# A change to a kernel

A Trainium2 kernel in raw Bass. Each change is traced through the code before it is run; then its result is given, and at the end why.

## The inputs

From the reference program:

~~~python
D_MODEL = 1024
BATCH = 1
SEQ = 256
DEPTH = 1
N_HEADS = 8
HEAD_DIM = 64
ATTN_WIDTH = N_HEADS * HEAD_DIM
MOBA_BLOCK = 256
MOBA_TOPK = 3
MOBA_Q_CHUNK = 64
POOL_WINDOWS = (2, 4, 8, 16)
POOL_GROUPS = len(POOL_WINDOWS)
POOL_WIDTH = D_MODEL // 2
POOL_GROUP_WIDTH = POOL_WIDTH // POOL_GROUPS
N_BRANCHES = 2
IN_WIDTH = 3 * ATTN_WIDTH + POOL_WIDTH + N_BRANCHES * D_MODEL
REL_BUCKETS = 32
REL_MAX_DIST = 128
N_EXPERT_GROUPS = 4
EXPERTS_PER_GROUP = 8
N_EXPERTS = N_EXPERT_GROUPS * EXPERTS_PER_GROUP
EXPERT_TOPK = 2
D_EXPERT = D_MODEL // 2
N_MOD = 6
EPS = 1e-6
NEG_INF = -1e30
DEPTH_2 = 2
HGRN_WIDTH = D_MODEL // 4
HGRN_HEADS = HGRN_WIDTH // HEAD_DIM
HGRN_CHUNK = 64
FOURIER_WIDTH = D_MODEL // 4
FOURIER_GROUPS = FOURIER_WIDTH // HEAD_DIM
ATTN_WIDTH_2 = D_MODEL // 2
ATTN_HEADS = ATTN_WIDTH_2 // HEAD_DIM
MIX_WIDTH = HGRN_WIDTH + FOURIER_WIDTH + ATTN_WIDTH_2
DILATED_PATTERNS = ((128, 1), (512, 4), (2048, 16))
ROPE_THETA = 10000.0
D_FF = 4 * D_MODEL
def setup_inputs(seed=0):
    out = dict(first_inputs(seed))
    for name, value in second_inputs(seed + 1).items():
        if name != "x":
            out[name + "_2"] = value
    return out
def setup_inputs(seed=0):
    import zlib
    import numpy as np
    out = dict(_drawn_inputs(seed))
    spreads = {}
    factors = {'norm1_g': 3.507,
     'b_gate': 8.0,
     'rel_bias': 2.692,
     'b_router_group': 8.0,
     'b_router_expert': 6.841,
     'attn_norm_w_2': 3.903,
     'hgrn_lower_bounds_2': 4.699,
     'final_norm_w_2': 2.698}
    for name, (base, spread) in spreads.items():
        noise = np.random.default_rng([zlib.crc32(name.encode()), seed]).standard_normal(out[name].shape)
        drawn = base * np.exp(spread * noise) if base else spread * noise
        out[name] = jnp.asarray(drawn.astype(out[name].dtype))
    for name, factor in factors.items():
        out[name] = (out[name] * factor).astype(out[name].dtype)
    return out
~~~

## The kernel

This version passes the check below. Parts that the changes do not touch are left out, as marked.

~~~python
import concourse.bass as bass
import concourse.mybir as mybir
import numpy as np
from concourse.alu_op_type import AluOpType as ALU
F32 = mybir.dt.float32
I32 = mybir.dt.int32
ACT = mybir.ActivationFunctionType
AX = mybir.AxisListType
P = 128
D = 1024
S = 256
KC = D // P
ST = S // P
HEADS, DH = 8, 64
# ... lines 15 to 17 left out
BUCKETS = 32
GROUPS, PER_GROUP = 4, 8
NE = GROUPS * PER_GROUP
SLOTS = 64
# ... lines 22 to 33 left out
TILE = 2048
# ... lines 35 to 39 left out
PRM = {}
# ... lines 41 to 118 left out
T_EXP = T_ADA + T_IN + T_BRANCH + T_OUT
# ... lines 120 to 146 left out
    slot, use, before, last, uses = [], [], [], {}, {}
# ... lines 148 to 155 left out
SEMS = ("x_in prm_in prm_late memory_set cst_in late_in tab_in pool_in row_out bias_in mask_in slots_in result_out slots_freed modulated "
# ... lines 157 to 159 left out
        "mix_half o_half col_a col_b x_kept last_up last_down pick_ready pickw_ready gathered x_dve gy_act gy_dve "
# ... lines 161 to 165 left out
class Count:
    def __init__(self, sem):
        self.sem, self.n = sem, 0
    def up(self, ins):
        ins.then_inc(self.sem, 1)
        self.n += 1
        return ins
class Use:
    def __init__(self, n, use, ap):
        self.n, self.use, self.ap = n, use, ap
class G:
    def __init__(self, nc, ctx, dram, out):
# ... lines 178 to 183 left out
        self.step = Count(self.s["dve_step"])
# ... lines 185 to 203 left out
        self.bank = [ctx.enter_context(nc.psum_tensor(f"bank{i}", [P, 512], F32)) for i in range(8)]
# ... lines 205 to 215 left out
    def c(self, name, a=0, n=None):
        lo, hi = CST[name]
        if name == "hmask":
            return self.pool_a[:, a:a + n]
        return self.cst[:, lo + a:(lo + a + n) if n is not None else hi]
    def take(self, e, key, n=None):
# ... lines 222 to 224 left out
        u = self.at[key] = Use(n, self.fills[n], self.bank[n][:, :])
# ... lines 226 to 250 left out
    def after(self, e):
        if self.step.n:
            e.wait_ge(self.step.sem, self.step.n)
# ... lines 254 to 256 left out
        self.add, self.causal, self.out, self.pbuf, self.ptbuf = add, causal, out, pbuf, ptbuf
# ... lines 258 to 262 left out
def memory(g):
# ... lines 264 to 274 left out
    g.v3, g.u3 = (t[:, :].rearrange("p (s f) -> p s f", s=ST) for t in (v, u))
# ... lines 276 to 286 left out
    g.mod = g.area("mod", 48)
# ... lines 288 to 295 left out
    g.rt = {n: g.area("rt_" + n, ST * NE) for n in ("comb", "sel", "one", "tmp", "picked", "over")}
    g.rt_g, g.rt_goh = g.area("rt_g", ST * GROUPS), g.area("rt_goh", ST * GROUPS)
# ... lines 298 to 313 left out
    g.a_s = g.area("a_s", EC * 2 * SLOTS)
# ... lines 315 to 317 left out
    x_all = g.area("x_all", KC * 2 * S)[:, :]
    g.x_all = x_all.rearrange("p (t k) -> p k t", k=KC)
    assert g.top <= k_off
    g.top = v_off
    g.pick, g.pickw = (g.area(n, ST * 2 * SLOTS) for n in ("pick", "pickw"))
# ... lines 323 to 327 left out
    g.ring += [x_all[:, 2 * KC * P:4 * KC * P], g.x_t]
# ... lines 329 to 333 left out
    g.h_tok = g.h_t[:, :].rearrange("p (s d) -> p s d", s=ST)
# ... lines 335 to 372 left out
def first_attention(g):
# ... lines 374 to 384 left out
    return Attn("a", 0, g.q3, g.k3, g.v3, add, True, g.att, g.pbuf, g.ptbuf, qk_ready, v_ready, first_score)
# ... lines 386 to 426 left out
def sp_program(sp, g):
# ... lines 428 to 430 left out
    for after, n in SPARE_AFTER.items():
        order.insert(order.index(after) + 1, T_EXP + FIRST_TILES[n])
# ... lines 433 to 438 left out
    for n in range(EARLY, PAIRS * 12, 2):
        halved = LAST_HALVES.get(n)
        first = slice(0, D if halved else TILE)
        for t in (T_EXP + n, T_EXP + n + 1):
            slot_free(sp, g, t)
            sp.dma_start(g.ring[SLOT[t]][:, first], w[t][:, first]).then_inc(g.slot_filled[SLOT[t]], 16)
# ... lines 445 to 452 left out
    with sp.If(most > CAP):
        with sp.Fori(0, PAIRS) as i:
            for ex in range(2):
                sp.wait_ge(g.s["over_done"], i * 2 + (ex + 1))
                for n in range(T_EXPERT):
                    t = T_EXP + 4 * (n // 2) + 2 * (n % 2) + ex
                    sp.dma_start(g.ring[n][:, :], w[bass.ds(i * 12 + t, 1)].rearrange("a p f -> (a p) f")).then_inc(g.s["over_filled"], 16)
# ... lines 460 to 467 left out
def pe_norm_added(e, g, n):
# ... lines 469 to 472 left out
    for k in range(last + 1):
        ins = e.matmul(u.ap[:, 0:S], g.c("ones"), sq[:, k, :], start=k == 0, stop=k == last)
    g.last(u, ins)
def pe_norm_first(e, g):
    u = g.take(e, ("ss", 0))
    for k in range(KC):
        e.wait_ge(g.s["squares"], k // 2 + 1)
        ins = e.matmul(u.ap[:, 0:S], g.c("ones"), g.sq[:, k, :], start=k == 0, stop=k == KC - 1)
    g.last(u, ins)
def pe_norm_last(e, g):
    u = g.take(e, ("ss", 6))
    for k in (0, KC - 2, KC - 1):
# ... lines 485 to 488 left out
        ins = e.matmul(u.ap[:, 0:S], g.c("ones"), g.sq2[:, k, :], start=k == 0, stop=k == KC - 1)
    g.last(u, ins)
def pe_norm_two(e, g):
    u = g.take(e, ("ss", 2))
    for n, sq in enumerate((g.sq2, g.sq3)):
        e.wait_ge(g.s["two_added"], n + 1)
        ins = e.matmul(u.ap[:, n * S:(n + 1) * S], g.c("ones"), sq[:, 0, :], start=True, stop=True)
# ... lines 496 to 498 left out
def pe_chunk(e, g, key, w, j, width, kc, acts, ready, bank=None):
    u = g.take(e, key, bank)
    for k in range(kc):
        ready(k)
        ins = e.matmul(u.ap[:, 0:S], w[:, k * width + j * P:k * width + (j + 1) * P], acts[:, k, :], start=k == 0, stop=k == kc - 1)
# ... lines 504 to 507 left out
    for tt in range(ST):
# ... lines 509 to 530 left out
def pe_mix(e, g, A, c):
# ... lines 532 to 536 left out
    for kt in range(ST):
        for j in range(2):
            pt, hd, lo = A.ptbuf[(2 * c + j) % 4], 2 * c + j, DH * j
            to, of = (0, S) if kt == 0 else (S - w, w)
            ins = e.matmul(u.ap[lo:lo + DH, to:S], A.v[:, kt, hd * DH:(hd + 1) * DH], pt[:, kt * S:kt * S + of], start=kt == 0, stop=kt == 1)
# ... lines 542 to 551 left out
def pe_unread(e, g, n):
    e.wait_ge(g.s["memory_set"], 1)
    twice = g.c("ones").unsqueeze(1).to_broadcast([P, 2, P])
    for i in range(n):
        e.matmul(g.bank[5][:, 0:S].rearrange("p (n t) -> p n t", n=2), g.c("ones"), twice, start=True, stop=True)
def pe_first(e, g, A):
    for half in range(2):
        u = g.take(e, ("c", half), 6 + half)
        if half == 0:
            e.wait_ge(g.s["memory_set"], 1)
            e.wait_ge(g.s["c_in"], 16)
        g.last(u, e.matmul(u.ap, g.c("ones")[0:1, :], g.cact[0:1, half * 512:(half + 1) * 512], start=True, stop=True))
# ... lines 564 to 614 left out
        for tt in range(ST):
# ... lines 616 to 620 left out
    g.last(u, e.matmul(u.ap[:, 0:36], g.c("ones"), g.shift_sum, start=True, stop=True))
# ... lines 622 to 645 left out
    for tt in range(ST):
        u = g.take(e, ("z", tt), 4 + tt) if k == 0 else g.at["z", tt]
        ins = e.matmul(u.ap[:, 0:36], g.xs[:, k, tt * P:(tt + 1) * P], g.p("w_router", k * 36, 36), start=k == 0, stop=k == KC - 1)
# ... lines 649 to 652 left out
def pe_turn_tokens(e, g, n, bank):
    u = g.take(e, ("h_tok", n), bank)
    for j in range(4):
        k, tt = 4 * (n % 2) + j, n // 2
        e.wait_ge(g.s["h_scaled"], KC + k + 1)
        ins = e.transpose(u.ap[:, j * P:(j + 1) * P], g.xs[:, k, tt * P:(tt + 1) * P], g.c("ident"))
    g.last(u, ins)
def pe_keep_busy(e, g, n):
    u = g.take(e, ("unread",), 6)
    e.wait_ge(g.s["h_scaled"], 2 * KC)
    four = g.c("ones").unsqueeze(1).to_broadcast([P, 4, P])
    for i in range(n):
        ins = e.matmul(u.ap[:, 0:512].rearrange("p (n t) -> p n t", n=4), g.c("ones"), four, start=True, stop=True)
    g.last(u, ins)
def pe_route(e, g):
# ... lines 668 to 673 left out
    for tt in range(ST):
        ins = e.matmul(u.ap[:, tt:tt + 1], g.sq[:, 0, tt * P:(tt + 1) * P], g.c("ones", 0, 1), start=tt == 0, stop=True, skip_group_check=True)
# ... lines 676 to 680 left out
    tri, ones = g.slot_cst[:, 0:P], g.c("ones")
    u = g.take(e, ("rank",), 2)
    e.wait_ge(g.s["slots_in"], 16)
    e.wait_ge(g.s["picked"], 1)
    e.matmul(u.ap[:, 0:2 * NE], tri, g.rt["picked"][:, :], start=True, stop=False)
    e.wait_ge(g.s["summed"], 1)
    e.wait_ge(g.s["memory_set"], 2)
    e.matmul(u.ap[:, 0:NE], ones, g.before_0, start=False, stop=False)
    e.matmul(u.ap[:, NE:2 * NE], ones, g.through_0, start=False, stop=False)
    g.last(u, e.matmul(u.ap[:, 0:2 * NE], ones, g.before_1.unsqueeze(1).to_broadcast([P, ST, NE]), start=False, stop=True))
    u = g.take(e, ("count",), 3)
    for n, (a, b) in enumerate(((g.before_0, g.before_1), (g.through_0, g.through_1))):
# ... lines 693 to 698 stand in the diff
            ins = e.matmul(g.bank[bank + k // 4][:, (k % 4) * P:(k % 4 + 1) * P], g.h_tok[:, tt, k * P:(k + 1) * P],
                           g.pick[:, tt * P:(tt + 1) * P], start=tt == 0, stop=tt == 1)
        if k % 4 == 3:
            ins.then_inc(g.s["gathered"], 1)
def pe_columns(e, g, tile, bank, blocks, stat, first, last, at=None):
    halved = LAST_HALVES.get(tile - T_EXP)
    pair = [g.filled(e, tile + ex) for ex in range(2)]
    for m in at or range(blocks):
        if halved and m == 2:
            e.wait_ge(g.s[halved], 32)
        for ex in range(2):
            ins = e.matmul(g.bank[bank][ex * SLOTS:(ex + 1) * SLOTS, :], stat(m, ex),
                           pair[ex][:, m * 512:(m + 1) * 512], start=first and m == 0, stop=last and m == blocks - 1)
            if m == blocks - 1:
                ins.then_inc(g.s["col_b" if ex else "col_a"], 1)
def pe_scatter(e, g, p, half, at=range(4)):
    gy, put = g.gy, g.put
    e.wait_ge(g.s["gy_dve" if half else "gy_act"], p + 1)
    for oc in range(4 * half + at[0], 4 * half + at[-1] + 1):
        ins = e.matmul(g.bank[4 + oc // 2][:, (oc % 2) * S:(oc % 2 + 1) * S], gy[:, oc * P:(oc + 1) * P], put[:, :],
                       start=p == oc % 2 == 0, stop=False, skip_group_check=True)
        if p == PAIRS - 1 and oc % 2 == 1:
            ins.then_inc(g.s["last_scattered"], 1)
def pe_experts(e, g):
    s = g.s
    assert g.owed == 0
    for n in range(4, 8):
        g.idle(e, n)
# ... lines 727 to 733 stand in the diff
        tile, b = T_EXP + 12 * p, 2 * (p % 2)
# ... lines 735 to 744 stand in the diff
        for half in range(2):
            pe_columns(e, g, tile + 4 + 2 * half, b + 1, 4, x(half), half == 0, half == 1)
        if p:
            pe_scatter(e, g, p - 1, 1, (0, 1))
        if p == PAIRS - 1:
            break
        e.wait_ge(s["act_ready"], p + 1)
        for f in range(EC):
            ins = e.transpose(g.bank[b][:, f * P:(f + 1) * P], g.act[:, f * P:(f + 1) * P], g.c("ident"))
# ... lines 754 to 757 left out
        for tt in range(ST):
            ins = e.transpose(g.bank[b + 1][:, tt * P:(tt + 1) * P], g.pickw[:, tt * P:(tt + 1) * P], g.c("ident"))
# ... lines 760 to 762 left out
        if p < CHUNKS - 1:
            e.wait_ge(s["pick_ready"], p + 2)
            pe_gather(e, g, 2 - b)
        e.wait_ge(s["put_ready"], p + 1)
        pe_columns(e, g, tile + 10, b + 1, EC, a, True, True)
    for half in range(2):
        e.wait_ge(s["act_ready"], PAIRS + half)
        for f in range(2 * half, 2 * half + 2):
            ins = e.transpose(g.bank[b + 1 if half else 2 - b][:, f * P:(f + 1) * P], g.act[:, f * P:(f + 1) * P], g.c("ident"))
        ins.then_inc(s["act_turned"], 1)
        if not half:
            pe_scatter(e, g, PAIRS - 2, 1, (2, 3))
    e.wait_ge(s["pickw_ready"], PAIRS)
    for tt in range(ST):
        ins = e.transpose(g.bank[3 - b][:, tt * P:(tt + 1) * P], g.pickw[:, tt * P:(tt + 1) * P], g.c("ident"))
    ins.then_inc(s["put_turned"], 1)
    for half in range(2):
        e.wait_ge(s["a_copied"], PAIRS + half)
        pe_columns(e, g, tile + 8, b, EC, a, True, True, (2 * half, 2 * half + 1))
# ... lines 782 to 787 left out
def pe_over(e, g):
    e.wait_ge(g.s["most_known"], 1)
    most = e.value_load(g.most[0:1, 0:1])
    g.over_from = e.bass.cur_bb
    e.br_cond(most > CAP, "pe_over_all", "pe_layers")
    e.bass.switch_bb("pe_layers")
def pe_over_all(e, g):
# ... lines 795 to 797 left out
    for n in range(4):
        for j in range(4):
            k, tt = 2 * n + j // 2, j % 2
            ins = e.transpose(g.bank[n][:, j * P:(j + 1) * P], g.h_tok[:, tt, k * P:(k + 1) * P], g.c("ident"))
        ins.then_inc(s["over_ready"], 1)
    e.wait_ge(s["over_h"], KC)
    with e.Fori(0, NE) as i:
        e.wait_ge(s["over_diag"], i * 2 + 2)
        for tt in range(ST):
            ins = e.matmul(g.bank[0][:, tt * P:(tt + 1) * P], g.c("ones"), g.over_dg[:, tt * P:(tt + 1) * P], start=True, stop=True)
# ... lines 808 to 810 left out
        for fc in range(EC):
            if fc >= 2:
                e.wait_ge(s["over_a"], i * 4 + (fc - 1))
            for which in range(2):
                b = g.bank[(fc % 2) * 2 + which]
# ... lines 816 to 820 left out
        for oc in range(KC):
            for k in range(EC):
                c = k * 512 + (oc % 4) * P
                ins = e.matmul(g.bank[4 + oc // 2][:, (oc % 2) * S:(oc % 2 + 1) * S], g.ring[4 + oc // 4][:, c:c + P], g.over_act[:, k, :],
# ... lines 825 to 827 left out
def pe_layer(e, g, l):
# ... lines 829 to 872 left out
        ins = e.matmul(u.ap[:, c * S:(c + 1) * S], g.c("headones"), g.tmp4[:, c, :], start=True, stop=True)
# ... lines 874 to 876 left out
    for c in range(2):
        u = g.take(e, ("four", l, c))
# ... lines 879 to 912 left out
    for j in range(2):
        w = g.filled(e, layer_tile(l, 16 + j))
        for jj in range(2):
            oc = 2 * j + jj
            pe_chunk(e, g, ("up", l, oc), w, jj, 256, KC, g.xw, raw(1))
# ... lines 918 to 937 left out
def pe_seven(e, g, l, i):
# ... lines 939 to 951 left out
    def product(u, at, a, act, first):
        for k in range(4):
            ins = e.matmul(u.ap[:, at * P:(at + 1) * P], a[:, k, :], act[:, k, :], start=k == 0 and (of == 1 or (b == 0 and first)),
# ... lines 955 to 964 left out
    ins = product(x, 1, a12, b21, False)
    if b == of - 1:
        g.last(x, ins)
    ins = product(y, 3, a22, t4, False)
# ... lines 969 to 971 left out
def pe_hgrn(e, g, l, dr, c):
# ... lines 973 to 989 left out
    for tt in range(ST):
        us = [g.take(e, ("lv", l, dr, c, tt, j)) for j in range(2)]
        for lv in range(NM):
            for j in range(2):
                lo = DH * j
                for b in range(2):
                    t = slice(tt * P + HB * b, tt * P + HB * b + HB)
# ... lines 997 to 1003 left out
def pe_hgrn_out(e, g, l):
# ... lines 1005 to 1010 left out
    for c in range(2):
        u = g.take(e, ("o", l, c))
        for tt in range(ST):
            for far in range(2):
                for j in range(2):
                    lo, hd = DH * j, 2 * c + j
                    v = slice(hd * DH, (hd + 1) * DH)
# ... lines 1018 to 1067 left out
def pe_out_first(e, g, l, out):
# ... lines 1069 to 1071 left out
    for jj in range(2):
        for k in range(4):
            if k < 2:
                e.wait_ge(g.s["hg_ready"], l + 1)
            else:
                g.evac(e, "four", l, k - 2)
# ... lines 1078 to 1080 left out
def pe_program(e, g):
# ... lines 1082 to 1091 left out
    with e.bass.body("pe_over_all", parent=g.over_from, valid_engines=[e.engine]):
        pe_over_all(e, g)
    e.bass.switch_bb("pe_end")
# ... lines 1095 to 1102 left out
def act_attention_step(e, g, A, c):
# ... lines 1104 to 1108 left out
    if 1 <= c <= 4:
        for j in range(2):
# ... lines 1111 to 1114 left out
            g.read((A.name, "t", c - 1, j), e.copy(A.ptbuf[(2 * (c - 1) + j) % 4][:, 0:w], ps[:, 0:w]))
    if 2 <= c <= 5:
        ps = g.full(e, A.name, "m", c - 2)
        e.wait_ge(g.s["mix_half"], A.base // 4 + c - 1)
        g.read((A.name, "m", c - 2), e.copy(A.out[:, c - 2, :], ps[:, 0:S]))
def act_first(e, g, A):
# ... lines 1121 to 1123 left out
    first = PRM["b_gate"][0]
    e.dma_start(g.cact[0:1, :], g.dram["c"]).then_inc(s["c_in"], 16)
    e.dma_start(g.prm[:, 0:first], g.dram["prm"][:, 0:first]).then_inc(s["prm_in"], 16)
    for n, src in enumerate((g.dram["tab"][0:BUCKETS, :], g.dram["tab"][BUCKETS:BUCKETS + 1, :].to_broadcast([HEADS, NB_ROW]), g.dram["rel"])):
        to = (g.tab[0:BUCKETS, :], g.tab_neg[0:HEADS, :], g.rb[0:BUCKETS, :])[n]
        e.dma_start(to, src).then_inc(s["tab_in"], 16)
    e.wait_ge(s["memory_set"], 1)
    e.activation(g.small[:, 46:47], g.c("ones", 0, 1), ACT.Silu)
    for half in range(2):
        ps = g.full(e, "c", half)
        if half == 0:
            g.full(e, "c", 1)
        g.read(("c", half), e.activation(g.cact[:, half * 512:(half + 1) * 512], ps, ACT.Silu))
# ... lines 1137 to 1139 left out
    e.activation(g.small[:, 47:48], g.c("ones", 0, 1), ACT.Sqrt)
    act_root(e, g, 0, g.rs, g.scr)
    for k in range(KC):
# ... lines 1143 to 1145 left out
        e.activation(g.h[:, k, :], g.h[:, k, :], ACT.Identity, scale=g.sc1[:, k:k + 1], bias=g.mod[:, k:k + 1]).then_inc(s["h_shifted"], 1)
    e.dma_start(g.cst[:, P:early], g.dram["cst"][:, P:early]).then_inc(s["cst_in"], 16)
    e.dma_start(g.posi[:, :], g.dram["pos"].to_broadcast([P, S])).then_inc(s["cst_in"], 16)
    e.dma_start(g.prm[:, first:], g.dram["prm"][:, first:]).then_inc(s["prm_late"], 16)
    e.dma_start(g.pool_a[:, :], g.dram["cst"][:, a0:a1]).then_inc(s["pool_in"], 16)
    for oc in range(8):
        ps = g.full(e, "qk", oc)
        g.read(("qk", oc), e.copy((g.q3 if oc < 4 else g.k3)[:, oc % 4, :], ps[:, 0:S]))
# ... lines 1154 to 1168 left out
    for gr in range(4):
        ps = g.full(e, "dif", gr)
        g.read(("dif", gr), e.copy(g.pbuf[gr], ps[:, 0:S]))
# ... lines 1172 to 1174 left out
    e.activation(g.small[:, 44:45], g.c("ones", 0, 1), ACT.Sqrt)
    for k in range(KC):
        g.evac(e, "out", k)
        e.activation(g.sq[:, k, :], g.x[:, k, :], ACT.Square).then_inc(s["squares"], 1)
    g.evac(e, "ss", 1)
    e.activation(g.rms, g.rms, ACT.Sqrt).then_inc(s["root"], 1)
def act_place(e, g, p):
    s = g.s
    to = {ex: g.x_s[:, :, ex * SLOTS:(ex + 1) * SLOTS] for ex in range(2)}
# ... lines 1184 to 1199 stand in the diff
def act_experts(e, g):
    s = g.s
    act_place(e, g, 0)
    for p in range(PAIRS):
        b = 2 * (p % 2)
        for n in ("col_a", "col_b"):
            e.wait_ge(s[n], 6 * p + 2)
        if p:
            e.wait_ge(s["act_turned"], p)
        e.activation(g.act[:, :], g.bank[b][:, :], ACT.Silu).then_inc(s["silu_done"], 1)
        if p < PAIRS - 1:
            e.wait_ge(s["act_turned"], p + 1)
            e.copy(g.a_s[:, :], g.bank[b][:, :]).then_inc(s["a_copied"], 1)
            e.wait_ge(s["put_turned"], p + 1)
            e.copy(g.put[:, :], g.bank[b + 1][:, 0:S]).then_inc(s["put_ready"], 1)
            act_place(e, g, p + 1)
        else:
            for half in range(2):
                two = slice(half * 256, half * 256 + 256)
                e.wait_ge(s["act_turned"], p + half + 1)
                e.copy(g.a_s[:, two], g.bank[b + 1 if half else 2 - b][:, two]).then_inc(s["a_copied"], 1)
            e.wait_ge(s["put_turned"], p + 1)
            e.copy(g.put[:, :], g.bank[3 - b][:, 0:S]).then_inc(s["put_ready"], 1)
        for n in ("col_a", "col_b"):
            e.wait_ge(s[n], 6 * p + 5)
        e.copy(g.gy[:, 0:512], g.bank[b][:, :]).then_inc(s["gy_act"], 1)
def act_over(e, g):
# ... lines 1227 to 1229 left out
    with e.If(most > CAP):
        for n in range(4):
            e.wait_ge(s["over_ready"], 4)
            for k in (2 * n, 2 * n + 1):
                e.activation(g.h[:, k, :], g.bank[n][:, (k % 2) * S:(k % 2 + 1) * S], ACT.Identity, bias=g.mod[:, 24 + k:25 + k]).then_inc(s["over_h"], 1)
        with e.Fori(0, NE) as i:
            e.wait_ge(s["over_cb"], i + 1)
            e.copy(g.over_cbs, g.bank[0][:, 0:S]).then_inc(s["over_cbs"], 1)
            for fc in range(EC):
                e.wait_ge(s["over_gate"], i * 4 + (fc + 1))
                e.activation(g.over_act[:, fc, :], g.bank[(fc % 2) * 2][:, 0:S], ACT.Silu).then_inc(s["over_silu"], 1)
def act_layer(e, g, l):
# ... lines 1242 to 1252 left out
    def evict(oc):
# ... lines 1254 to 1258 left out
        elif oc < 10:
            if l == 0 and oc == 8:
                e.wait_ge(s["x_out"], KC)
            g.read(("in", l, oc), e.copy(g.uT[:, oc - 8, :], ps))
        else:
            g.read(("in", l, oc), e.copy((g.cq if oc < 14 else g.ck)[:, (oc - 10) % 4, :], ps))
    def tokens(j):
        for tt in range(ST):
            ps = g.full(e, "av", l, j, tt)[:, 0:256]
            dst = g.av[:, tt, :] if j == 0 else g.cv[:, tt, (j - 1) * 256:j * 256]
            g.read(("av", l, j, tt), e.copy(dst, ps))
# ... lines 1270 to 1296 left out
    D = g.D[1].rearrange("p (h s x) -> p h s x", h=4, s=ST)
    for b in range(2):
        rows = slice(HB * b, HB * b + HB)
        e.copy(AT[rows, :, :, b, :], D[rows]).then_inc(s["placed"], 1)
    tokens(1)
    o, inv = g.sg[:, 0:2, :], g.sg[:, 2:4, :]
    for c in range(2):
        ps = g.full(e, "o", l, c)[:, 0:S]
        e.wait_ge(g.s["o_half"], 2 * l + c + 1)
        g.read(("o", l, c), e.copy(o[:, c, :], ps))
        g.evac(e, "o", l, c)
        e.activation(g.tmp4[:, c, :], o[:, c, :], ACT.Square).then_inc(s["o_square"], 1)
    for c in range(2):
        ps = g.full(e, "V", l, c)[:, 0:S]
        e.wait_ge(s["ex_in"], 32 * (l + 1))
        g.read(("V", l, c), e.copy(g.V[:, c, :], ps))
# ... lines 1313 to 1316 left out
    for c in range(2):
        ps = g.full(e, "four", l, c)[:, 0:S]
        e.wait_ge(s["decay"], 32 * (l + 1))
        g.read(("four", l, c), e.copy(g.mix[:, 2 + c, :], ps))
# ... lines 1321 to 1335 left out
    for i in range(UPS):
        two = g.hid[:, 4 + 2 * i:6 + 2 * i, :]
        act_first_product(e, g, ("up7", l, i))
        g.evac(e, "up7", l, i, 1)
        e.activation(two, two, ACT.Relu).then_inc(s["relu_done"], 1)
        e.wait_ge(s["relu_done"], UPS * l + i + 1)
        e.activation(two, two, ACT.Square).then_inc(s["hid_ready"], 1)
def act_first_product(e, g, key):
    x = g.full(e, *key, 0)
    e.copy(g.one_a, x[:, 0:P]).then_inc(g.s["first_product"], 1)
# ... lines 1346 to 1352 left out
def act_turn_halves(e, g, l, which):
# ... lines 1354 to 1358 left out
    for q in range(4):
        to = q ^ 1
        e.dma_start(dst[32 * to:32 * to + 32, :, :], src[32 * q:32 * q + 32, :, :]).then_inc(g.s["k_turned" if which else "q_turned"], 16)
# ... lines 1362 to 1371 left out
def act_layer_turn(e, g, l, c):
    for h in (2 * c, 2 * c + 1):
# ... lines 1374 to 1377 left out
        g.read(("t", l, h), e.copy(g.prob_t[h % 4], ps))
def act_layer_mix(e, g, l, c):
    ps = g.full(e, "m", l, c)
    e.wait_ge(g.s["mix_half"], 4 * (l + 1) + c + 1)
    g.read(("m", l, c), e.copy(g.mix[:, 4 + c, :], ps[:, 0:S]))
# ... lines 1383 to 1387 left out
def act_far(e, g, l, dr):
    AT = g.AT.rearrange("p (c j) (s b x) -> p j c s b x", j=2, s=ST, b=2)
    rows = slice(HB * dr, HB * dr + HB)
    for j in range(2):
        ps = g.full(e, "far", l, dr, j)
        e.copy(g.AL[:, (4 * dr + 2 * j) * P:(4 * dr + 2 * j + 2) * P], ps[:, 0:2 * P]).then_inc(g.s["far_out"], 1)
        g.read(("far", l, dr, j), e.copy(AT[rows, j, :, :, 1 - dr, :], ps[rows, S:2 * S].rearrange("p (c s x) -> p c s x", c=2, s=ST)))
def act_program(e, g):
# ... lines 1396 to 1398 left out
    for n in (0, 2, 1, 3):
        ps = g.full(e, "h_tok", n)
        tt = n // 2
        g.read(("h_tok", n), e.activation(g.h_tok[:, tt, (n % 2) * 512:(n % 2 + 1) * 512], ps, ACT.Identity, scale=g.rms[:, tt:tt + 1]))
# ... lines 1403 to 1414 left out
    for tt in range(ST):
        t = slice(tt * P, (tt + 1) * P)
        e.wait_ge(g.s["last_recip"], tt + 1)
        e.activation(g.rs2[:, t], g.scr2[:, t], ACT.Sqrt).then_inc(g.s["last_root"], 1)
    for tt in range(ST):
# ... lines 1420 to 1423 left out
    ins = e.tensor_scalar(scr, ps, 1.0 / n, EPS, ALU.mult, ALU.add)
# ... lines 1425 to 1450 left out
    ins = e.tensor_tensor_reduce(out=pr, in0=ps[:, 0:nk], in1=A.add(hd, qt), scale=-DH ** -0.5, scalar=-NEG, op0=ALU.add, op1=ALU.min,
                                 accum_out=g.small[:, 2 * s:2 * s + 1])
    g.read((A.name, "s", c, j, qt), ins)
def dve_one_prob(e, g, A, s):
    pr, total = A.pbuf[s % 8][:, 0:A.keys(s % 2)], g.small[:, 2 * s + 1:2 * s + 2]
    e.wait_ge(g.s["row_exp"], A.base + s + 1)
    g.step.up(e.reciprocal(total, total))
    g.after(e)
# ... lines 1459 to 1461 left out
def dve_ada(e, g, n):
# ... lines 1463 to 1467 left out
    for block in (2 * n, 2 * n + 1):
        o = w[:, (block % 2) * D:(block % 2 + 1) * D]
        ins = e.tensor_tensor_reduce(out=o, in0=o, in1=g.cact, scale=1.0, scalar=g.p("b_ada", block, 1), op0=ALU.mult, op1=ALU.add,
                                     accum_out=g.mod[:, block:block + 1])
# ... lines 1472 to 1476 left out
def dve_first(e, g, A):
    s, step = g.s, g.step
# ... lines 1479 to 1482 left out
    for m in range(4):
        two = slice(2 * m, 2 * m + 2)
# ... lines 1485 to 1488 left out
        e.scalar_tensor_tensor(out=g.sc1[:, two], in0=g.mod[:, 8 + 2 * m:10 + 2 * m], scalar=1.0, in1=g.p("g1", 2 * m, 2),
# ... lines 1490 to 1499 left out
    for j in range(4):
        if j:
            dve_ada(e, g, 8 + j)
        for tt in range(ST):
            ps = g.full(e, "vu", j, tt)
            g.read(("vu", j, tt), e.tensor_copy((g.v3 if j < 2 else g.u3)[:, tt, (j % 2) * 256:(j % 2 + 1) * 256], ps[:, 0:256]))
# ... lines 1506 to 1513 left out
    e.tensor_tensor(g.shift_parts.rearrange("p (k r) -> p k r", k=KC), g.p("w_router").rearrange("p (k r) -> p k r", k=KC),
                    g.mod[:, 24:32].unsqueeze(2).to_broadcast([P, KC, 36]), ALU.mult).then_inc(s["shift_routed"], 1)
# ... lines 1516 to 1534 left out
    step.up(e.scalar_tensor_tensor(out=g.sc2[:, :], in0=g.mod[:, 32:40], scalar=1.0, in1=g.p("g2"), op0=ALU.add, op1=ALU.mult))
    sc2_done = step.n
    for oc in range(KC):
# ... lines 1538 to 1542 left out
        g.read(("out", oc), e.scalar_tensor_tensor(out=g.x[:, oc, :], in0=ps[:, 0:S], scalar=g.mod[:, 16 + oc:17 + oc], in1=g.x[:, oc, :],
# ... lines 1544 to 1554 left out
def dve_angles(e, g):
    s, step = g.s, g.step
# ... lines 1557 to 1563 left out
    def d(ins):
        step.up(ins)
        g.after(e)
# ... lines 1567 to 1580 left out
def dve_bounds_first(e, g):
    s, step = g.s, g.step
    raw, m, e0 = g.p("lb_raw"), g.small[:, 48:52], g.small[:, 52:60]
    def d(ins):
        step.up(ins)
        g.after(e)
# ... lines 1587 to 1589 left out
def dve_bounds(e, g):
    s, step = g.s, g.step
    lb, m, e0, total = g.lb, g.small[:, 48:52], g.small[:, 52:60], g.small[:, 60:64]
    def d(ins):
        step.up(ins)
        g.after(e)
    step.up(e.tensor_tensor(g.gfw[:, :], g.p("gf"), g.p("layer", 0, KC), ALU.mult))
# ... lines 1597 to 1606 left out
def dve_route(e, g):
    s, step, rt = g.s, g.step, g.rt
    z, g3, goh3 = g.z, *(a[:, :].rearrange("p (s n) -> p s n", s=ST) for a in (g.rt_g, g.rt_goh))
    v4 = lambda a: a[:, :].rearrange("p (s n e) -> p s n e", s=ST, n=GROUPS)
    v3 = lambda a: a[:, :].rearrange("p (s e) -> p s e", s=ST)
    bc = lambda a, n: a.unsqueeze(2).to_broadcast([P, ST, n])
    stat = [g.rt_m[:, n * ST:(n + 1) * ST] for n in range(16)]
    m, total, e1, pg, fi, df, w1, w2 = stat[0:8]
    tops = stat[8:10]
    fis = stat[10:12]
    sel, one, tmp, comb = rt["sel"], rt["one"], rt["tmp"], rt["comb"]
    def d(ins):
        step.up(ins)
        g.after(e)
    for tt in range(ST):
        ps = g.full(e, "z", tt)
        if tt == 0:
            e.wait_ge(s["rms_ready"], 1)
        g.read(("z", tt), e.scalar_tensor_tensor(out=z[:, tt, :], in0=ps[:, 0:36], scalar=g.rms[:, tt:tt + 1], in1=g.zb, op0=ALU.mult, op1=ALU.add))
# ... lines 1626 to 1637 stand in the diff
    oh4 = goh3.unsqueeze(3).to_broadcast([P, ST, GROUPS, PER_GROUP])
# ... lines 1639 to 1646 stand in the diff
            d(e.scalar_tensor_tensor(out=sel[:, :], in0=one[:, :], scalar=3 * NEG, in1=sel[:, :], op0=ALU.mult, op1=ALU.add))
    e.tensor_tensor(rt["picked"][:, :], one[:, :], tmp[:, :], ALU.max).then_inc(s["picked"], 1)
    e.wait_ge(s["picked"], 1)
    e.tensor_tensor_scan(out=g.running_all, data0=g.c("ones", 0, 1).to_broadcast([P, ST * NE]), data1=rt["picked"][:, :], initial=0.0, op0=ALU.mult,
                         op1=ALU.add).then_inc(s["summed"], 1)
    e.tensor_tensor(df, tops[1], tops[0], ALU.subtract).then_inc(s["route_exp_in"], 1)
    e.wait_ge(s["route_exp_out"], 1)
    d(e.tensor_reduce(total, g3, AX.X, ALU.add))
    d(e.reciprocal(pg, total))
    e.wait_ge(s["picked"], 1)
# ... lines 1657 to 1659 left out
    ins = e.scalar_tensor_tensor(out=g.place, in0=ps[:, 0:2 * NE].rearrange("p (s e) -> p s e", s=ST), scalar=1.0 - 2 * P,
                                 in1=v3(rt["picked"]), op0=ALU.add, op1=ALU.mult)
# ... lines 1662 to 1664 left out
    d(e.tensor_reduce(later, g.place, AX.X, ALU.max))
    d(e.tensor_reduce(sooner, g.place, AX.X, ALU.add))
    d(e.tensor_tensor(sooner, sooner, later, ALU.subtract))
    dve_chunk_picks(e, g, 0)
    ps = g.full(e, "count")
    d(e.scalar_tensor_tensor(out=g.start, in0=ps[:, 0:NE], scalar=-2.0 * P, in1=g.ready, op0=ALU.add, op1=ALU.min))
    e.tensor_copy(g.start_i[:, :], g.start).then_inc(s["starts_ready"], 1)
    d(e.tensor_tensor(g.rank[:, :, 0:NE], g.place, g.start.unsqueeze(1).to_broadcast([P, ST, NE]), ALU.subtract))
    e.wait_ge(s["route_exp_out"], 2)
    d(e.tensor_scalar(w1, df, 1.0, None, ALU.add))
# ... lines 1675 to 1685 stand in the diff
    d(e.tensor_reduce(g.cnt_f[:, :], sel[:, 0:NE], AX.X, ALU.max))
    e.tensor_copy(g.most[:, :], g.cnt_f[:, :]).then_inc(s["most_known"], 1)
    d(e.tensor_scalar(g.over, g.rank[:, :, 0:NE], float(CAP + 1), None, ALU.is_ge))
    d(e.tensor_tensor(g.over, g.over, v3(comb), ALU.mult))
def dve_chunk_picks(e, g, c):
    at = g.ends
    if c:
        g.step.up(e.tensor_scalar(g.ends_c, g.ends, float(P * c), None, ALU.subtract))
        g.after(e)
        at = g.ends_c
    for tt in range(ST):
        o = g.pick[:, tt * P:(tt + 1) * P]
        g.step.up(e.tensor_scalar(o, g.iota, at[:, tt:tt + 1], None, ALU.is_equal))
    for tt in range(ST):
        o = g.pick[:, tt * P:(tt + 1) * P]
        g.after(e)
        ins = e.scalar_tensor_tensor(out=o, in0=g.iota, scalar=at[:, ST + tt:ST + tt + 1], in1=o, op0=ALU.is_equal, op1=ALU.add)
    ins.then_inc(g.s["pick_ready"], 1)
def dve_weights_picked(e, g, p):
    for tt in range(ST):
        for j in range(2):
            o, ex = g.pickw[:, (2 * tt + j) * SLOTS:(2 * tt + j + 1) * SLOTS], 2 * p + j
            ins = e.tensor_scalar(o, g.iota[:, 0:SLOTS], g.rank[:, tt, ex:ex + 1], g.comb[:, tt, ex:ex + 1], ALU.is_equal, ALU.mult)
# ... lines 1709 to 1721 stand in the diff
        if p:
            e.wait_ge(s["put_turned"], p)
        dve_weights_picked(e, g, p)
        for n in ("col_a", "col_b"):
            e.wait_ge(s[n], 6 * p + 4)
        e.wait_ge(s["silu_done"], p + 1)
        for two in (slice(0, 512),) if p < PAIRS - 1 else (slice(0, 256), slice(256, 512)):
            e.tensor_tensor(g.act[:, two], g.act[:, two], g.bank[b + 1][:, two], ALU.mult).then_inc(s["act_ready"], 1)
        if p < CHUNKS - 1:
            dve_chunk_in(e, g, p + 1, 2 - b)
# ... lines 1732 to 1735 left out
        e.tensor_copy(g.gy[:, 512:1024], g.bank[b + 1][:, :]).then_inc(s["gy_dve"], 1)
def dve_over(e, g):
    s = g.s
    most = e.value_load(g.most[0:1, 0:1])
    with e.If(most > CAP):
        e.wait_ge(s["over_h"], KC)
        with e.Fori(0, NE) as i:
            e.wait_ge(s["over_done"], i + 1)
            for tt in range(ST):
                e.tensor_scalar(g.over_dg[:, tt * P:(tt + 1) * P], g.c("ident"), g.over[:, tt, bass.ds(i, 1)], None,
                                ALU.mult).then_inc(s["over_diag"], 1)
            e.wait_ge(s["over_cbs"], i + 1)
            for fc in range(EC):
# ... lines 1749 to 1751 left out
                e.tensor_tensor(a, a, g.bank[(fc % 2) * 2 + 1][:, 0:S], ALU.mult).then_inc(s["over_mul"], 1)
# ... lines 1753 to 1760 left out
def dve_add_two(e, g):
    added = [0, 0]
    for j in range(1, 4):
        for n, sq in enumerate((g.sq2, g.sq3)):
# ... lines 1765 to 1767 left out
            g.step.up(e.tensor_tensor(sq[:, 0:2, :], sq[:, 0:2, :], sq[:, 2 * j:2 * j + 2, :], ALU.add))
# ... lines 1769 to 1772 left out
def dve_norm_two(e, g):
    ps = g.full(e, "ss", 2)
    g.step.up(e.tensor_scalar(g.inv1, ps[:, 0:S], 1.0 / D, EPS, ALU.mult, ALU.add))
    g.after(e)
    e.reciprocal(g.inv1, g.inv1).then_inc(g.s["recip"], 1)
    e.wait_ge(g.s["recip"], 3)
    ins = e.scalar_tensor_tensor(out=g.inv12, in0=ps[:, S:2 * S], scalar=1.0 / D, in1=g.inv1, op0=ALU.mult, op1=ALU.mult)
    g.read(("ss", 2), ins)
    g.evac(e, "ss", 2)
    g.step.up(e.tensor_scalar(g.inv12, g.inv12, EPS, None, ALU.add))
    g.after(e)
    g.step.up(e.reciprocal(g.inv12, g.inv12))
    g.after(e)
    e.tensor_tensor(g.scr2, g.inv12, g.inv1, ALU.mult).then_inc(g.s["recip"], 1)
def dve_add_squares(e, g, n, j, per, sq=None):
    e.wait_ge(g.s["squares"], SQUARES[n] + j + 1)
    if j > 1:
        g.after(e)
    sq = g.sq2 if sq is None else sq
    to = sq[:, 0:per, :]
    ins = e.tensor_tensor(to, to, sq[:, j * per:(j + 1) * per, :], ALU.add)
    if j == (KC // per - 1 if n < 6 else KC - 3):
        ins.then_inc(g.s["sq_added"], 1)
    else:
        g.step.up(ins)
def dve_layer(e, g, l):
    s, step = g.s, g.step
# ... lines 1800 to 1823 left out
    lead = g.c("ones", 0, 1).to_broadcast([P, S])
    e.wait_ge(s["log_f"], l + 1)
    for c in range(4):
        rev = slice(None, None, -1) if c >= 2 else slice(None)
# ... lines 1828 to 1839 left out
    cos, sin = (g.rope[:, o:o + S].unsqueeze(1).to_broadcast([P, 2, S]) for o in (0, S))
# ... lines 1841 to 1883 left out
    for oc in range(4):
        ps = g.full(e, "up", l, oc)
        g.read(("up", l, oc), e.tensor_tensor(g.hid[:, oc, :], ps[:, 0:S], g.rs2, ALU.mult))
    for oc in range(4):
        g.evac(e, "up", l, oc)
        ins = e.scalar_tensor_tensor(out=g.hid[:, oc, :], in0=g.hid[:, oc, :], scalar=0.0, in1=g.hid[:, oc, :], op0=ALU.max,
                               op1=ALU.mult)
    step.up(ins)
# ... lines 1892 to 1894 left out
    for i in range(SEVENS):
# ... lines 1896 to 1898 left out
        elif b == of - 1:
# ... lines 1900 to 1902 left out
            two = g.x[:, 2 * mp:2 * mp + 2, :].rearrange("p c t -> p (c t)")
            ins = e.tensor_tensor(two, two, g.pair_c, ALU.add)
            if mp == 3:
                step.up(ins)
# ... lines 1907 to 1924 left out
    for jj in range(2):
        k = KC - 2 + jj
        ps = g.full(e, "down", l, jj)
        g.after(e)
# ... lines 1929 to 1934 left out
def dve_weight_sums(e, g, l, i):
# ... lines 1936 to 1940 left out
    g.step.up(e.tensor_tensor(s1, a21, a22, ALU.add))
    first = g.step.n
    g.step.up(e.tensor_tensor(s3, a11, a21, ALU.subtract))
    e.wait_ge(g.step.sem, first)
    g.step.up(e.tensor_tensor(s2, s1, a11, ALU.subtract))
    g.after(e)
    e.tensor_tensor(s4, a12, s2, ALU.subtract).then_inc(g.s["sum_ready"], 1)
def dve_differences(e, g, a, diff, t1=None):
    (b11, b12), (b21, b22) = token_quarters(a)
    t2, t3, t4 = diff
    g.step.up(e.tensor_tensor(t3, b22, b12, ALU.subtract))
    g.after(e)
    t1 = b12 if t1 is None else t1
    g.step.up(e.tensor_tensor(t1, b12, b11, ALU.subtract))
    g.after(e)
    g.step.up(e.tensor_tensor(t2, b22, t1, ALU.subtract))
    g.after(e)
    e.tensor_tensor(t4, b21, t2, ALU.subtract).then_inc(g.s["diff_ready"], 1)
def dve_seven(e, g, key, n, out):
    two = lambda a: a.rearrange("p (n t) -> p n t", n=2)
    twice = lambda a: a.unsqueeze(1).to_broadcast([P, 2, P])
    x = g.full(e, *key, 0)
    e.wait_ge(g.s["first_product"], n)
    g.read((*key, 0), e.tensor_tensor(two(out[:, 0:256]), twice(g.one_a), two(x[:, P:3 * P]), ALU.add))
    g.evac(e, *key, 0)
    y = g.full(e, *key, 1)
    g.step.up(e.tensor_tensor(two(g.pair_a), twice(out[:, P:2 * P]), two(y[:, 0:2 * P]), ALU.add))
    g.after(e)
    g.step.up(e.tensor_tensor(out[:, P:3 * P], g.pair_a, y[:, 2 * P:4 * P], ALU.add))
    g.read((*key, 1), e.tensor_tensor(out[:, 3 * P:4 * P], g.pair_a[:, P:2 * P], y[:, 0:P], ALU.add))
def dve_layer_score(e, g, l, h):
# ... lines 1972 to 1978 left out
    for qt in range(ST):
        half = slice(qt * S, (qt + 1) * S)
        ins = e.tensor_tensor_reduce(out=pr[:, half], in0=ps[:, half], in1=g.c("lnmask", qt * S, S), scale=-DH ** -0.5, scalar=-NEG,
# ... lines 1982 to 1985 left out
def dve_layer_prob(e, g, l, h):
    total = g.small[:, 4 * h + 2:4 * h + 4]
    e.wait_ge(g.s["score_exp"], 16 * l + 2 * h + 2)
    g.step.up(e.reciprocal(total, total))
    g.after(e)
    for qt in range(ST):
        pr = g.prob[h % 4][:, qt * S:(qt + 1) * S]
        ins = e.tensor_scalar(pr, pr, total[:, qt:qt + 1], None, ALU.mult)
# ... lines 1994 to 2002 left out
def dve_decay_gap(e, g, l, dr, lv):
# ... lines 2004 to 2006 left out
    if lv >= HALVED:
        e.wait_ge(s["decay"], 2 * u - 2)
        for c in range(2):
            cv, o = (a.rearrange("p (n h) -> p n h", h=BLOCK) for a in (g.cum[:, 2 * dr + c, :], X[:, c, :]))
            mid = cv[:, :, 1 + dr:2 + dr].to_broadcast([P, S // BLOCK, BLOCK])
# ... lines 2012 to 2017 left out
    mid = (cv[:, :, 0, hh - 1:hh] if dr == 0 else cv[:, :, 1, 0:1]).to_broadcast([P, nb, hh])
# ... lines 2019 to 2052 left out
        for tt in range(ST):
# ... lines 2054 to 2064 left out
def dve_last(e, g):
    s = g.s
    ps = g.full(e, "ss", 6)
    for tt in range(ST):
        t = slice(tt * P, (tt + 1) * P)
        g.step.up(e.tensor_scalar(g.scr2[:, t], ps[:, t], 1.0 / D, EPS, ALU.mult, ALU.add))
    for tt in range(ST):
        t = slice(tt * P, (tt + 1) * P)
        g.after(e)
        e.reciprocal(g.scr2[:, t], g.scr2[:, t]).then_inc(s["last_recip"], 1)
    for tt in range(ST):
        t = slice(tt * P, (tt + 1) * P)
        e.wait_ge(s["last_root"], tt + 1)
        half = g.h_t[:, tt * KC * P:(tt + 1) * KC * P].rearrange("p (k t) -> p k t", k=KC)
        e.tensor_tensor(half, g.xw[:, :, t], g.rs2[:, t].unsqueeze(1).to_broadcast([P, KC, P]), ALU.mult).then_inc(s["h_last"], 1)
def dve_program(e, g):
# ... lines 2081 to 2086 left out
    for k in range(KC + 1):
        if k < KC:
            e.wait_ge(g.s["last_scattered"], k // 2 + 1)
            ps = g.bank[4 + k // 2][:, (k % 2) * S:(k % 2 + 1) * S]
            e.scalar_tensor_tensor(out=g.x[:, k, :], in0=ps, scalar=g.mod[:, 40 + k:41 + k], in1=g.x[:, k, :], op0=ALU.mult,
# ... lines 2092 to 2098 left out
def pool_program(e, g):
    s = g.s
    e.memset(g.c("ones"), 1.0).then_inc(s["memory_set"], 1)
# ... lines 2102 to 2105 left out
    for qt in range(ST):
        nk = (qt + 1) * P
        src = bass.AP(g.dram["row"].tensor, 0, [[1, P], [NB_ROW, HEADS], [1, nk]])
# ... lines 2109 to 2120 left out
def pool_fold(e, g, l):
    for c in range(2):
        g.evac(e, "in", l, 8 + c)
    up, down = g.uT[:, :, 1:P], g.uT[:, :, S - 1:P:-1]
    e.tensor_copy(g.fold[:, :, :, 0], g.uT.rearrange("p c (n t) -> p c n t", n=2)[:, :, :, 0]).then_inc(g.s["folded"], 1)
    e.tensor_tensor(g.fold[:, :, 0, 1:P], up, down, ALU.add).then_inc(g.s["folded"], 1)
    e.tensor_tensor(g.fold[:, :, 1, 1:P], up, down, ALU.subtract).then_inc(g.s["folded"], 1)
# ... lines 2128 to 2146 left out
def kernel(**inputs):
# ... lines 2148 to 2157 left out
    first = np.empty((T_EXP, P, TILE), np.float32)
    ada = a["w_ada"][0].T.reshape(T_ADA, 2, P, D).transpose(0, 2, 1, 3).reshape(T_ADA, P, TILE)
    for place, parts in ((ada_tile, ada), (in_tile, cols(w_in, 256)), (branch_tile, branch)):
        for n, part in enumerate(parts):
            first[place(n)] = part
    tiles = [first]
# ... lines 2164 to 2209 left out
~~~

## The check

Each version is built for the chip and then run in the instruction-level simulator with its race detector on. The run must end, and the outputs must be finite and agree with the reference within bounds. A version can fail by a data race, a semaphore race, a deadlock, NaN or inf, wrong values, a read of memory that it has not written, or a refusal by the build. The simulator fills memory that was never written with NaN and refuses most reads of bytes that still belong to an earlier tile.

## Change 1, to the kernel above

~~~diff
--- before.py
+++ after.py
@@ -693,6 +693,16 @@
         e.matmul(u.ap[:, n * NE:(n + 1) * NE], ones, a, start=True, stop=False)
         ins = e.matmul(u.ap[:, n * NE:(n + 1) * NE], ones, b, start=False, stop=True)
     g.last(u, ins)
+    for i in range(2):
+        e.matmul(g.bank[6][:, 0:S].rearrange("p (n t) -> p n t", n=2), ones, ones.unsqueeze(1).to_broadcast([P, 2, P]), start=True, stop=True)
+FIRST_BANKS = (0, 1, 4, 5)
+def pe_gather_first(e, g):
+    for k in range(KC):
+        for tt in range(ST):
+            ins = e.matmul(g.bank[FIRST_BANKS[k // 2]][:, (k % 2) * P:(k % 2 + 1) * P], g.h_tok[:, tt, k * P:(k + 1) * P],
+                           g.pick[:, tt * P:(tt + 1) * P], start=tt == 0, stop=tt == 1)
+        if k % 2 == 1:
+            ins.then_inc(g.s["gathered"], 1)
 def pe_gather(e, g, bank):
     for k in range(KC):
         for tt in range(ST):
@@ -727,7 +737,7 @@
     for n in range(2):
         g.idle(e, n)
     e.wait_ge(s["pick_ready"], 1)
-    pe_gather(e, g, 0)
+    pe_gather_first(e, g)
     for n in range(2, 4):
         g.idle(e, n)
     for p in range(PAIRS):
@@ -735,10 +745,10 @@
         x = lambda half: lambda m, ex: g.x_s[:, 4 * half + m, ex * SLOTS:(ex + 1) * SLOTS]
         a = lambda m, ex: g.a_s[:, m * P + ex * SLOTS:m * P + (ex + 1) * SLOTS]
         if p:
-            e.wait_ge(s["x_placed"], 2 * p + 4)
+            e.wait_ge(s["x_placed"], 2 * p + 8)
         for half in range(2):
             if p == 0:
-                e.wait_ge(s["x_placed"], 2 * half + 2)
+                e.wait_ge(s["x_placed"], 4 * half + 4)
             pe_columns(e, g, tile + 2 * half, b, 4, x(half), half == 0, half == 1)
         if p:
             pe_scatter(e, g, p - 1, 0)
@@ -1184,16 +1194,16 @@
     if p == 0:
         e.wait_ge(s["starts_ready"], 1)
         first = e.value_load(g.start_i[0:1, 1:2], min_val=0, max_val=P * gathered_by(0) - SLOTS)
-        for h in range(2):
-            four = slice(4 * h, 4 * h + 4)
-            e.wait_ge(s["x_dve"], h + 1)
-            e.copy(to[1][:, four, :], g.x_all[:, four, bass.ds(first, SLOTS)]).then_inc(s["x_placed"], 1)
-            e.copy(to[0][:, four, :], g.x_all[:, four, 0:SLOTS]).then_inc(s["x_placed"], 1)
+        for q in range(4):
+            two = slice(2 * q, 2 * q + 2)
+            e.wait_ge(s["x_dve"], q + 1)
+            e.copy(to[1][:, two, :], g.x_all[:, two, bass.ds(first, SLOTS)]).then_inc(s["x_placed"], 1)
+            e.copy(to[0][:, two, :], g.x_all[:, two, 0:SLOTS]).then_inc(s["x_placed"], 1)
         return
     for ex in range(2):
         first = e.value_load(g.start_i[0:1, 2 * p + ex:2 * p + ex + 1], min_val=0, max_val=P * gathered_by(p) - SLOTS)
         if p < CHUNKS:
-            e.wait_ge(s["x_dve"], 2 * p + 2)
+            e.wait_ge(s["x_dve"], 2 * p + 4)
         for c in ("col_a", "col_b"):
             e.wait_ge(s[c], 6 * p - 2)
         e.copy(to[ex], g.x_all[:, :, bass.ds(first, SLOTS)]).then_inc(s["x_placed"], 1)
@@ -1626,12 +1636,12 @@
     for tt in range(ST):
         g.evac(e, "z", tt)
     zg = z[:, :, 0:GROUPS]
-    first4 = g.c("first4").unsqueeze(1).to_broadcast([P, ST, GROUPS])
-    first32 = g.c("first32").unsqueeze(1).to_broadcast([P, ST, NE])
     d(e.tensor_reduce(m, zg, AX.X, ALU.max))
+    for tt in range(ST):
+        step.up(e.scalar_tensor_tensor(out=goh3[:, tt, :], in0=z[:, tt, 0:GROUPS], scalar=m[:, tt:tt + 1], in1=g.c("first4"),
+                                       op0=ALU.is_equal, op1=ALU.mult))
     e.tensor_tensor(g3, zg, bc(m, GROUPS), ALU.subtract).then_inc(s["route_exp_in"], 1)
-    d(e.tensor_tensor(goh3, zg, bc(m, GROUPS), ALU.is_equal))
-    d(e.tensor_tensor(goh3, goh3, first4, ALU.mult))
+    g.after(e)
     d(e.tensor_reduce(e1, goh3, AX.X, ALU.max))
     d(e.tensor_tensor(goh3, goh3, bc(e1, GROUPS), ALU.is_equal))
     d(e.tensor_scalar(goh3, goh3, 0.5, -2.0 * NEG, ALU.subtract, ALU.mult))
@@ -1639,8 +1649,10 @@
     d(e.tensor_tensor(v4(sel), z[:, :, GROUPS:36].rearrange("p s (n e) -> p s n e", n=GROUPS), oh4, ALU.min))
     for n, oh in enumerate((one, tmp)):
         d(e.tensor_reduce(tops[n], v3(sel), AX.X, ALU.max))
-        d(e.tensor_tensor(v3(oh), v3(sel), bc(tops[n], NE), ALU.is_equal))
-        d(e.tensor_tensor(v3(oh), v3(oh), first32, ALU.mult))
+        for tt in range(ST):
+            step.up(e.scalar_tensor_tensor(out=v3(oh)[:, tt, :], in0=v3(sel)[:, tt, :], scalar=tops[n][:, tt:tt + 1], in1=g.c("first32"),
+                                           op0=ALU.is_equal, op1=ALU.mult))
+        g.after(e)
         d(e.tensor_reduce(fis[n], v3(oh), AX.X, ALU.max))
         d(e.tensor_tensor(v3(oh), v3(oh), bc(fis[n], NE), ALU.is_equal))
         if n == 0:
@@ -1675,11 +1687,13 @@
     d(e.reciprocal(w1, w1))
     d(e.tensor_tensor(w2, df, w1, ALU.mult))
     d(e.tensor_tensor(w1, w1, pg, ALU.mult))
+    dve_first_in(e, g, 0)
     d(e.tensor_tensor(w2, w2, pg, ALU.mult))
     d(e.tensor_tensor(v3(one), v3(one), bc(w1, NE), ALU.mult))
     d(e.tensor_tensor(v3(tmp), v3(tmp), bc(w2, NE), ALU.mult))
     d(e.tensor_tensor(comb[:, :], one[:, :], tmp[:, :], ALU.add))
     d(e.tensor_copy(g.comb[:, :, 0:NE], v3(comb)))
+    dve_first_in(e, g, 1)
     ps = g.full(e, "count")
     g.read(("count",), e.scalar_tensor_tensor(out=sel[:, 0:NE], in0=ps[:, NE:2 * NE], scalar=-2.0 * P, in1=g.start, op0=ALU.add, op1=ALU.subtract))
     g.evac(e, "count")
@@ -1709,13 +1723,19 @@
     ins.then_inc(g.s["pickw_ready"], 1)
 def dve_chunk_in(e, g, c, bank):
     for half in range(2):
-        e.wait_ge(g.s["gathered"], 2 * c + half + 1)
+        e.wait_ge(g.s["gathered"], 2 * c + half + 3)
         e.tensor_tensor(g.x_all[:, 4 * half:4 * half + 4, c * P:(c + 1) * P],
                         g.bank[bank + half][:, :].rearrange("p (k t) -> p k t", k=4),
                         g.mod[:, 24 + 4 * half:28 + 4 * half].unsqueeze(2).to_broadcast([P, 4, P]), ALU.add).then_inc(g.s["x_dve"], 1)
+def dve_first_in(e, g, q):
+    two = slice(2 * q, 2 * q + 2)
+    e.wait_ge(g.s["gathered"], q + 1)
+    e.tensor_tensor(g.x_all[:, two, 0:P], g.bank[FIRST_BANKS[q]][:, 0:2 * P].rearrange("p (k t) -> p k t", k=2),
+                    g.mod[:, 24 + 2 * q:26 + 2 * q].unsqueeze(2).to_broadcast([P, 2, P]), ALU.add).then_inc(g.s["x_dve"], 1)
 def dve_experts(e, g):
     s = g.s
-    dve_chunk_in(e, g, 0, 0)
+    dve_first_in(e, g, 2)
+    dve_first_in(e, g, 3)
     dve_chunk_picks(e, g, 1)
     for p in range(PAIRS):
         b = 2 * (p % 2)
~~~

### Trace

1. The hunks in order.
- Tail of `pe_route`: two unread `ones` matmuls into `g.bank[6][:, 0:S]`, with no `take`, no wait and no increment.
- `pe_gather_first`: chunk 0 is gathered into banks 0, 1, 4, 5, columns 0:256 of each, with four `gathered` increments in place of two.
- `pe_experts`: calls it; the `x_placed` waits become `2p+8` and `4*half+4`.
- `act_place`: for p == 0, four quarters, `x_dve` waits 1..4, eight `x_placed` increments; the later `x_dve` wait becomes `2p+4`.
- `dve_route`: `is_equal` and `mult` are fused per `tt`, for `goh3` and for `one`/`tmp`.
- `dve_route`: `dve_first_in` 0 and 1 are placed among the weight arithmetic.
- `dve_chunk_in` waits `2c+half+3`; new `dve_first_in`; `dve_experts` calls it for 2 and 3.

2. Layout of the first gather. k = 0, 1 go to bank 0, columns 0:128 and 128:256. k = 2, 3 go to bank 1, k = 4, 5 to bank 4, k = 6, 7 to bank 5. Each k is a closed group (`start=tt == 0, stop=tt == 1`). The second group's start clears bits of a finished group only, and the Trainium skill, PSUM — Partial Sum Buffer, states that the data stays. `dve_first_in(q)` reads `bank[FIRST_BANKS[q]][:, 0:256]` as [P, 2, 128], writes `x_all[:, 2q:2q+2, 0:P]` and adds `mod[:, 24+2q:26+2q]`. For q = 3 that is columns 30:32, the same shift columns that half 1 used for k = 6, 7. Shapes agree, and each instruction has one PSUM input.

3. `gathered`. Increments come after k = 1, 3, 5, 7, giving 1..4, and reader q waits q+1. Can the vector engine read bank 0 while the tensor engine writes it? After increment 1 the gather writes only banks 1, 4, 5. Chunk 1 gives 5 and 6, and the waits with c = 1 are 5 and 6. Chunk c ends at 2c+4, equal to `2c+1+3`. All increments come from matmuls, which complete in program order.

4. `x_dve`. The first chunk gives 1..4, and the scalar engine waits q+1 before copying k = 2q, 2q+1. Chunk c ends at 2c+4, matching `2 * p + 4`: p = 1 waits 6. For q = 0 the copy `x_all[:, two, ds(first, SLOTS)]` has the same `first` bound as before and lies in the k range just written.

5. `x_placed`. Place 0 gives 8. Half 0 needs k = 0..3, that is q = 0, 1, four copies, and waits 4; half 1 waits 8. Place p adds 2, so its total is 8+2p: p = 1 gives 10, and the wait is `2 * p + 8` = 10. The counts match on every trip.

6. Reuse of banks 0 and 1. `pe_columns(... b, ...)` at p = 0, half 0 writes bank 0 after `x_placed` ≥ 4. That follows `x_dve` ≥ 2, so the reads of banks 0 and 1 are complete. Bank 1 is written later still.

7. Banks 4 and 5. Were they free for the gather? `for n in range(4, 8): g.idle(e, n)` stands before it, and the `z` uses in banks 4 and 5 are tracked uses. Are they free afterwards for `pe_scatter`? The first scatter comes at p = 1, behind `x_placed` ≥ 8, hence `x_dve` ≥ 4, and both reads are done. Stale bits: `start=p == oc % 2 == 0` starts oc = 0 in bank 4 and oc = 2 in bank 5, clearing the bank, so the odd oc overwrites columns 256:512. The gather's leftovers in columns 0:256 are overwritten.

8. The two matmuls into bank 6. The operand form equals `pe_unread`, output [P, 2, 128] inside one bank. Does another engine touch bank 6 then? The printed bank-6 uses are `("c", 0)`, read early in `act_first`, and `("unread",)`, read by no printed line. The `h_tok` turns take a `bank` argument; the calls to `pe_turn_tokens` are left out. The scalar engine reads those four banks with `scale=g.rms`. The tensor engine reaches the new matmuls after `picked`, which follows the vector engine's wait on `rms_ready`, but no printed line ties `picked` to the end of the `h_tok` reads. `pe_keep_busy` does `g.take(e, ("unread",), 6)` after `h_scaled` reaches `2 * KC`, and the turns need `KC + k + 1`, in the same stretch. Banks 2 and 3 go to `rank` and `count`, 4 and 5 to `z`. Whether a turn lands in bank 6 is decided by lines left out, so the printed lines show no reader. Afterwards `g.idle(e, 6)` and the scatter into bank 6, with its own start at oc = 4, follow on the same engine.

9. Fused `goh3`. `m` is complete through `d(...)`. The two `scalar_tensor_tensor` compute (z == m) × `first4` per `tt`, the same value as the two removed instructions; `g.c("first4")` is [P, 4] against `z[:, tt, 0:4]`. `g.after(e)` waits for both `step` increments before the reduce into `e1`. The `g3` subtract sits between them and reads only `zg` and `m`. Its later reader on the vector engine waits `route_exp_out` 1. The removed lines carried only `d` waits.

10. Fused `one` and `tmp`. `tops[n]` is complete through `d`, `sel` likewise, including the update for n == 0. The two writes go to disjoint `tt` slices, and `g.after(e)` precedes the reduce into `fis[n]`. `first32` was read here before, at the same point, so its load is covered. All SBUF operands start at partition 0.

11. The moved waits: is there a cycle? `dve_first_in(0)` waits `gathered` 1 after `dve_chunk_picks(e, g, 0)` has raised `pick_ready`. The gather needs `idle` on banks 4..7, 0, 1 and `pick_ready`. The `count` read is released later, by `g.read(("count",), ...)`, but bank 3 is idled only after the gather (`for n in range(2, 4)`). The `rank` read of bank 2 precedes. The `h_tok` releases come from the scalar engine. The vector engine waits `route_exp_out` 2 before the first new wait, so the exponentials do not depend on it. `most_known` comes after `dve_first_in(1)`; `pe_over` waits on it, and its place in `pe_program` is left out, though it branches to the layers, after the experts. No cycle appears.

12. The earlier write to `x_all`. Do tokens 0:128 overlap something live in `dve_route`? The layout `p (t k)` puts them in the first 1024 floats, apart from the ring part `2*KC*P:4*KC*P`. `x_all` is allocated before `assert g.top <= k_off` and `g.top = v_off`; its aliases are left out. The write still follows `gathered`, hence every `h_tok` read and the router matmuls on `xs`. `rt`, `comb` and `rank` are read afterwards, and `rt` is an earlier separate `area`.

13. `g.pick` overwrite. `dve_chunk_picks(e, g, 1)` must follow the whole gather. It stands after `dve_first_in(3)`, which waits `gathered` 4, the last matmul. The write-after-read is ordered.

14. Weighing. All three semaphore recounts agree, and no fault is certain. The open risks are a conflict on bank 6 and an alias of `x_all`, both resting on lines left out. The riskiest printed access is the scatter's reuse of banks 4 and 5, closed by `e.wait_ge(s["x_placed"], 4 * half + 4)`. The forecast is a pass.

Verdict before the run: it passes the check (chance of passing: 77 in 100).

### Result

The version passed the check. It also gave the right result on a Trainium2 chip.

## Why change 1 passed

A near version failed with a data race:

~~~text
PsumBankConflict: PSUM bank conflict (core 0): DVE READ(bank0) and the earlier PE WRITE(bank0) both use PSUM bank 0, partitions 0-31, and nothing orders them: the earlier instruction is PE instruction #529 and engine DVE is only synchronized with PE instructions through #525.
Prior Instruction I-1289 :  PE Matmult out=[dt.float32@bank0_set+384:[[512, 128], [1, 128]]] in=[dt.float32@pick_100_set+128:[[256, 128], [1, 128]], dt.float32@h_set+1408:[[2048, 128], [1, 128]]] start_tensor_calc=False stop_tensor_calc=True tile_size=(128, 128) tile_position=(0, 0)  update:S[gathered]++1
[cut]
~~~

From that version to this one:

~~~diff
--- before.py
+++ after.py
@@ -696,4 +696,12 @@
     for i in range(2):
         e.matmul(g.bank[6][:, 0:S].rearrange("p (n t) -> p n t", n=2), ones, ones.unsqueeze(1).to_broadcast([P, 2, P]), start=True, stop=True)
+FIRST_BANKS = (0, 1, 4, 5)
+def pe_gather_first(e, g):
+    for k in range(KC):
+        for tt in range(ST):
+            ins = e.matmul(g.bank[FIRST_BANKS[k // 2]][:, (k % 2) * P:(k % 2 + 1) * P], g.h_tok[:, tt, k * P:(k + 1) * P],
+                           g.pick[:, tt * P:(tt + 1) * P], start=tt == 0, stop=tt == 1)
+        if k % 2 == 1:
+            ins.then_inc(g.s["gathered"], 1)
 def pe_gather(e, g, bank):
     for k in range(KC):
@@ -701,5 +709,5 @@
             ins = e.matmul(g.bank[bank + k // 4][:, (k % 4) * P:(k % 4 + 1) * P], g.h_tok[:, tt, k * P:(k + 1) * P],
                            g.pick[:, tt * P:(tt + 1) * P], start=tt == 0, stop=tt == 1)
-        if k % 2 == 1:
+        if k % 4 == 3:
             ins.then_inc(g.s["gathered"], 1)
 def pe_columns(e, g, tile, bank, blocks, stat, first, last, at=None):
@@ -730,5 +738,5 @@
         g.idle(e, n)
     e.wait_ge(s["pick_ready"], 1)
-    pe_gather(e, g, 0)
+    pe_gather_first(e, g)
     for n in range(2, 4):
         g.idle(e, n)
@@ -1716,12 +1724,12 @@
 def dve_chunk_in(e, g, c, bank):
     for half in range(2):
-        e.wait_ge(g.s["gathered"], 4 * c + 2 * half + 2)
+        e.wait_ge(g.s["gathered"], 2 * c + half + 3)
         e.tensor_tensor(g.x_all[:, 4 * half:4 * half + 4, c * P:(c + 1) * P],
                         g.bank[bank + half][:, :].rearrange("p (k t) -> p k t", k=4),
                         g.mod[:, 24 + 4 * half:28 + 4 * half].unsqueeze(2).to_broadcast([P, 4, P]), ALU.add).then_inc(g.s["x_dve"], 1)
 def dve_first_in(e, g, q):
-    two, half = slice(2 * q, 2 * q + 2), q % 2 * 2 * P
+    two = slice(2 * q, 2 * q + 2)
     e.wait_ge(g.s["gathered"], q + 1)
-    e.tensor_tensor(g.x_all[:, two, 0:P], g.bank[q // 2][:, half:half + 2 * P].rearrange("p (k t) -> p k t", k=2),
+    e.tensor_tensor(g.x_all[:, two, 0:P], g.bank[FIRST_BANKS[q]][:, 0:2 * P].rearrange("p (k t) -> p k t", k=2),
                     g.mod[:, 24 + 2 * q:26 + 2 * q].unsqueeze(2).to_broadcast([P, 2, P]), ALU.add).then_inc(g.s["x_dve"], 1)
 def dve_experts(e, g):
~~~

The most fragile place is the early read of chunk 0, which begins while the gather is still running. `dve_first_in(q)` waits `gathered` q+1 and reads `g.bank[FIRST_BANKS[q]][:, 0:2 * P]`. With `FIRST_BANKS = (0, 1, 4, 5)` each increment closes a whole bank, and the later gather matmuls write only other banks.

The near version incremented at `k % 2 == 1` but packed four k into a bank (`bank + k // 4`). Its read for q = 0 took columns 0:256 of bank 0 after increment 1, while k = 2, 3 still went to columns 256:512. The message names k = 3, tt = 1: output at +384 = 3 × 128, `h_set+1408` = 1024 + 384, `pick` at +128. It is #529, four matmuls after #525. The reader is likely `dve_first_in(0)`.

The rule comes from the Trainium skill, PSUM — Partial Sum Buffer: two engines collide on one bank and quadrant even at disjoint columns. The message agrees. The earlier kernel was safe because `k % 4 == 3` signalled only full banks. Reuse of banks 0, 1, 4 and 5 is closed by `e.wait_ge(s["x_placed"], 4 * half + 4)`.

The trace in hindsight. Step 3 decided it: after increment 1 the gather writes only banks 1, 4, 5. Steps 4 to 7 recount correctly.

Step 12 is right in "the first 1024 floats": tokens 0:128 with `KC` = 8 give 1024 floats, and the ring part it cites starts at 2048, so the separation holds. Its "hence every `h_tok` read" is false for the gather: `dve_first_in(0)` waits only `gathered` 1, and the matmuls for k = 2 to 7 and those of chunk 1 read `h_tok` after that increment. Step 8 misorders `pe_keep_busy`: its `g.take` stands before the wait on `h_scaled`, and only the matmuls follow that wait. Neither slip changes a semaphore count.

Steps 8, 11 and 12 rested on left-out lines: the banks given to `pe_turn_tokens`, the place of `pe_over`, and the aliases of `x_all`. The simulator run raised no race or deadlock there, and the chip run gave the right result. Step 14 ranked the scatter's reuse riskiest; the near version broke at the early read instead.

To carry over. When a PSUM producer's semaphore increments are made finer so that a reader can start earlier, check that each increment ends all writes to the bank and quadrant the reader then touches, since disjoint columns of one bank still conflict.
